# Transformer block: two gated FFNs around gated recurrence and windowed attention

A Trainium2 kernel in Tile, and a series of changes to it. Each change is traced through the code, then its result is given.

The kernel takes 512 tokens of width 1024 through a gated feed-forward layer, a mixer that joins a gated linear recurrence with windowed attention, and a second feed-forward layer. Every weight chunk of `worder` is loaded by `SP.dma_start` and split by ScalarE and VectorE into a high and a low float32r half, and `mm3` sums three products of the halves in a PSUM bank. Work that must lag behind the matmuls is written as generators: `start` runs the first stage, and each `tick()` counts down the `yield` value that releases the next stage. Large SBUF tiles share the 15 slots of the `b8` tag, and `u1`, `u2` and `u3` share one slot per tag in `upool`. Dependencies follow the order in which the code emits reads and writes, so a tick count decides whether a write stands before its reader.

## The inputs

The reference program's inputs, by name, type and shape:

~~~text
x: float32 [1, 512, 1024]
ffn1_pre_g: float32 [1, 1024]
ffn1_w_gu: float32 [1, 1024, 5632]
ffn1_w_down: float32 [1, 2816, 1024]
ffn1_post_g: float32 [1, 1024]
mix_pre_g: float32 [1, 1024]
w_in: float32 [1, 1024, 5632]
conv_w: float32 [1, 4, 1024]
conv_b: float32 [1, 1024]
lru_w_a: float32 [1, 16, 64, 64]
lru_b_a: float32 [1, 1024]
lru_w_x: float32 [1, 16, 64, 64]
lru_b_x: float32 [1, 1024]
lru_lambda: float32 [1, 1024]
attn_sinks: float32 [1, 16]
w_proj_lru: float32 [1, 1024, 1024]
w_proj_attn: float32 [1, 1024, 1024]
w_out: float32 [1, 1024, 1024]
mix_post_g: float32 [1, 1024]
ffn2_pre_g: float32 [1, 1024]
ffn2_w_gu: float32 [1, 1024, 5632]
ffn2_w_down: float32 [1, 2816, 1024]
ffn2_post_g: float32 [1, 1024]
~~~

## The kernel

This version passes the check below.

~~~python
from contextlib import ExitStack
import concourse.bass as bass
import concourse.tile as tile
from concourse import mybir
from concourse.masks import make_identity
from concourse._compat import with_exitstack
F32 = mybir.dt.float32
F32R = mybir.dt.float32r
AF = mybir.ActivationFunctionType
ALU = mybir.AluOpType
AX = mybir.AxisListType
PSUM = bass.MemoryType.PSUM
DRAM = bass.MemoryType.DRAM
P = 128
LRU_LAG = (2, 2)
ATT_LAG = (3, 2)
TAILS = (6, 7, 5)
FEATURE_LAG = {"b1": (3, 3, 3, 3), "b2": (3, 3, 3, 4)}
ATT_GATES, ATT_Q1 = (2, 3, 4, 5, 6, 7), (0, 1)
T = 512
NT = T // P
D = 1024
KD = D // P
FF = 2816
KF = FF // P
EPS = 1e-6
NH = 16
NKV = 4
HD = 64
SQRT_2_PI = 0.7978845608028654
GELU_C = 0.044715
@with_exitstack
def hybrid_block_kernel(ctx, tc, x, gains, gu1, dn1, w_x, w_gate, w_qkv, w_gl, w_ga, w_pl, w_pa,
                        w_o, gu2, dn2, vecs, bd, sinks, rope, mask, out):
    nc = tc.nc
    V, A, G, PE, SP = nc.vector, nc.scalar, nc.gpsimd, nc.tensor, nc.sync
    const = ctx.enter_context(tc.tile_pool(name="const", bufs=1))
    upool = ctx.enter_context(tc.tile_pool(name="upool", bufs=1))
    big = ctx.enter_context(tc.tile_pool(name="big", bufs=15))
    rawp = ctx.enter_context(tc.tile_pool(name="rawp", bufs=3))
    t4p = ctx.enter_context(tc.tile_pool(name="t4p", bufs=5))
    t2p = ctx.enter_context(tc.tile_pool(name="t2p", bufs=10))
    small = ctx.enter_context(tc.tile_pool(name="small", bufs=8))
    psum = ctx.enter_context(tc.tile_pool(name="psum", bufs=8, space=PSUM))
    dram = ctx.enter_context(tc.tile_pool(name="dram", bufs=1, space=DRAM))
    def bank(name):
        return psum.tile([P, 512], F32, name=name, tag="bank")
    def t4(name, dtype=F32):
        return t4p.tile([P, 1024], dtype, name=name, tag="t4")
    def t2(name, dtype=F32):
        return t2p.tile([P, 512], dtype, name=name, tag="t2")
    def b8(name, shape, dtype=F32):
        return big.tile(shape, dtype, name=name, tag="b8")
    def sm(name, n=1):
        return small.tile([P, n], F32, name=name, tag=f"sm{n}")
    worder = []
    for gu, dn in ((gu1, dn1), (gu2, dn2)):
        worder += [gu[j, i] for j in range(KF) for i in range(2)]
        worder += [dn[c] for c in range(KF)]
        if gu is gu1:
            worder += [w_x[c] for c in range(4)] + [w_qkv[0, i] for i in range(4)]
            worder += [w_x[c] for c in range(4, 8)] + [w_qkv[1, i] for i in range(4)]
            worder += [w_gate[c] for c in range(8)] + [w_qkv[2, i] for i in range(4)]
            worder += [w[c] for c in range(8) for w in (w_gl, w_pl)]
            worder += [w[c] for c in range(8) for w in (w_ga, w_pa)]
            worder += [w_o[c] for c in range(8)]
    AHEAD = 2
    RAHEAD = 3
    raws = []
    wready = []
    wdma = []
    wpos = [0]
    def wload(upto):
        while len(raws) < min(upto, len(worder)):
            n = len(raws)
            raw = rawp.tile([P, 1024], F32, name=f"wraw{n}", tag="wraw")
            wdma.append(SP.dma_start(raw, worder[n]))
            raws.append(raw)
    def wsplit(upto):
        while len(wready) < min(upto, len(worder)):
            n = len(wready)
            w = b8(f"w{n}", [P, 2, 1024], F32R)
            A.copy(w[:, 0, :], raws[n])
            V.tensor_tensor(out=w[:, 1, :], in0=raws[n], in1=w[:, 0, :].bitcast(F32),
                            op=ALU.subtract)
            wready.append((w[:, 0, :], w[:, 1, :]))
            wload(n + 1 + RAHEAD)
    def wget():
        i = wpos[0]
        wpos[0] += 1
        wsplit(i + 1 + AHEAD)
        return wready[i]
    live = []
    def start(gen):
        n = next(gen, None)
        if n is not None:
            live.append([gen, n])
    def tick():
        for item in list(live):
            item[1] -= 1
            if item[1] <= 0:
                n = next(item[0], None)
                if n is None:
                    live.remove(item)
                else:
                    item[1] = n
    def mm3(o, ah, al, bh, bl, start, stop):
        PE.matmul(o, lhsT=ah, rhs=bh, start=start, stop=False)
        PE.matmul(o, lhsT=ah, rhs=bl, start=False, stop=False)
        PE.matmul(o, lhsT=al, rhs=bh, start=False, stop=stop)
    def gain_pair(i, n, name):
        t = b8(name, [P, 2, D])
        for j in range(n):
            (SP if name == "g_pre1" else A).dma_start(t[:, j, :], gains[i + j].partition_broadcast(P))
        return t[:, 0, :], t[:, 1, :]
    xv = x.rearrange("(t p) d -> t p d", p=P)
    ov = out.rearrange("(t p) d -> t p d", p=P)
    xin = []
    for t in range(NT):
        xt = b8(f"x_{t}", [P, 2, D])
        SP.dma_start(xt[:, 0, :], xv[t])
        xin.append(xt)
        if t == 0:
            g_pre = gain_pair(0, 1, "g_pre1")[0]
        if t >= 1:
            wload(t)
    ident = const.tile([P, P], F32, name="ident")
    make_identity(nc, ident)
    mhalf = const.tile([P, 1], F32, name="mhalf")
    G.memset(mhalf, -0.5)
    def rstd(ms, name):
        r = sm(name)
        G.tensor_tensor(out=r, in0=ms, in1=mhalf, op=ALU.pow)
        return r
    def new_u(name):
        uh = upool.tile([P, KD, T], F32R, name=f"{name}h", tag="uh")
        ul = upool.tile([P, KD, T], F32R, name=f"{name}l", tag="ul")
        return uh, ul
    def normalise(h, un, t, g, name):
        ms = sm(f"{name}ms{t}")
        A.activation(un, h, AF.Square, scale=1.0 / 32.0, accum_out=ms)
        me = sm(f"{name}me{t}")
        V.tensor_scalar_add(me, ms, EPS)
        r = rstd(me, f"{name}r{t}")
        V.scalar_tensor_tensor(out=un, in0=h, scalar=r, in1=g, op0=ALU.mult, op1=ALU.mult)
        return un
    def to_features(un, t, u, name):
        uh, ul = u
        for half in range(2):
            b = bank(f"{name}tp{t}{half}")
            for i in range(4):
                k = 4 * half + i
                PE.transpose(out=b[:, i * P:(i + 1) * P], in_=un[:, k * P:(k + 1) * P], identity=ident)
            bv = b.rearrange("p (k t) -> p k t", k=4)
            sl = (slice(None), slice(4 * half, 4 * half + 4), slice(t * P, (t + 1) * P))
            A.copy(uh[sl], bv)
            V.tensor_tensor(out=ul[sl], in0=bv, in1=uh[sl].bitcast(F32), op=ALU.subtract)
    def post_norm(banks, t, g, rh, scale, name, dst=None):
        ms2 = sm(f"{name}ps{t}", 2)
        res, h = rh[:, 0, :], rh[:, 1, :]
        junk = t4(f"{name}sq{t}")
        cols = (slice(0, 512), slice(512, 1024))
        for i in range(2):
            A.activation(junk[:, cols[i]], banks[i], AF.Square, scale=1.0 / 32.0, accum_out=ms2[:, i:i + 1])
            V.scalar_tensor_tensor(out=h[:, cols[i]], in0=banks[i], scalar=scale, in1=g[:, cols[i]],
                                   op0=ALU.mult, op1=ALU.mult)
        me = sm(f"{name}pe{t}")
        V.tensor_scalar(out=me, in0=ms2[:, 0:1], scalar1=ms2[:, 1:2], scalar2=EPS, op0=ALU.add, op1=ALU.add)
        r = rstd(me, f"{name}pr{t}")
        if dst is None:
            V.scalar_tensor_tensor(out=h, in0=h, scalar=r, in1=res, op0=ALU.mult, op1=ALU.add)
            return h
        for i in range(2):
            V.scalar_tensor_tensor(out=h[:, cols[i]], in0=h[:, cols[i]], scalar=r, in1=res[:, cols[i]],
                                   op0=ALU.mult, op1=ALU.add)
            (SP if i == 0 else A).dma_start(dst[:, cols[i]], h[:, cols[i]])
    def feat_chunk(b, w, u, tok):
        wh, wl = w
        for k in range(KD):
            ks = slice(k * P, (k + 1) * P)
            mm3(b[:, tok], wh[:, ks], wl[:, ks], u[0][:, k, tok], u[1][:, k, tok], k == 0, k == KD - 1)
    ALL = slice(0, T)
    HALVES = (slice(0, T // 2), slice(T // 2, T))
    def first_four(u, name, done):
        first = []
        for i in range(4):
            first.append((wget(), bank(f"{name}{i}")))
        for tok in HALVES:
            for i, (w, b) in enumerate(first):
                feat_chunk(b, w, u, tok)
                tick()
                if tok is HALVES[1]:
                    done(i, b)
    def split_chunk(p, ph, pl, i):
        A.copy(ph[:, i, :], p[:, i, :])
        V.tensor_tensor(out=pl[:, i, :], in0=p[:, i, :], in1=ph[:, i, :].bitcast(F32), op=ALU.subtract)
    def gate_up(u, name):
        ps = []
        sp = []
        def split(c):
            if c % 4 == 0:
                sp.append((b8(f"{name}ph{c // 4}", [P, 4, T], F32R), b8(f"{name}pl{c // 4}", [P, 4, T], F32R)))
            split_chunk(ps[c // 4], *sp[-1], c % 4)
        def chunk(c):
            if c + 2 < KF and c >= 2:
                split(c + 2)
            return sp[c // 4]
        def tail(j, bg, bu):
            if j % 4 == 0:
                ps.append(b8(f"{name}p{j // 4}", [P, 4, T]))
            s = t2(f"{name}s{j}")
            A.activation(s, bg, AF.Tanh, scale=0.5)
            V.scalar_tensor_tensor(out=s, in0=s, scalar=1.0, in1=bg, op0=ALU.add, op1=ALU.mult)
            V.scalar_tensor_tensor(out=ps[-1][:, j % 4, :], in0=s, scalar=0.5, in1=bu, op0=ALU.mult, op1=ALU.mult)
        bs = []
        def done(i, b):
            bs.append(b)
            if i % 2 == 1:
                tail(i // 2, bs[i - 1], b)
        first_four(u, f"{name}f", done)
        for j in range(2, KF):
            bb = []
            for i in range(2):
                w = wget()
                b = bank(f"{name}g{j}{i}")
                feat_chunk(b, w, u, ALL)
                tick()
                bb.append(b)
            tail(j, *bb)
            if j >= KF - 4:
                split(j - KF + 4)
        return chunk
    def token_out(chunk, n, epilogue, name, tail_n):
        banks = {}
        def block(t, c, w, half):
            ph, pl = chunks[c]
            ts_ = slice(t * P, (t + 1) * P)
            if (t, half) not in banks:
                banks[t, half] = bank(f"{name}o{t}{half}")
            ns = slice(half * 512, (half + 1) * 512)
            mm3(banks[t, half], ph[:, c % 4, ts_], pl[:, c % 4, ts_], w[0][:, ns], w[1][:, ns], c == 0, c == n - 1)
        chunks = {}
        tail = []
        for c in range(n):
            w = wget()
            chunks[c] = chunk(c)
            if c < n - tail_n:
                for t in range(NT):
                    for half in range(2):
                        block(t, c, w, half)
                tick()
            else:
                tail.append((c, w))
        for t in range(NT):
            for half in range(2):
                for c, w in tail:
                    block(t, c, w, half)
            start(epilogue(t, (banks[t, 0], banks[t, 1])))
            tick()
    def boundary(src, dst, g_post, g_pre, u, scale, name):
        rhs = []
        def residual():
            t = len(rhs)
            if t < NT:
                rh = b8(f"{name}rh{t}", [P, 2, D])
                A.dma_start(rh[:, 0, :], src[t])
                rhs.append(rh)
        residual()
        residual()
        def epilogue(t, banks):
            residual()
            h = post_norm(banks, t, g_post, rhs[t], scale, f"{name}q", dst[t] if g_pre is None else None)
            if g_pre is None:
                return
            un = normalise(h, t4(f"{name}un{t}"), t, g_pre, f"{name}n")
            A.dma_start(dst[t], h)
            yield FEATURE_LAG[name][t]
            to_features(un, t, u, f"{name}n")
        return epilogue
    u1 = new_u("u1")
    def first_norm(t):
        un = normalise(xin[t][:, 0, :], xin[t][:, 1, :], t, g_pre, "n1")
        if t >= 2:
            yield t - 1
        to_features(un, t, u1, "n1")
    for t in range(NT):
        start(first_norm(t))
        if t < 2:
            wsplit(t + 1)
    chunk1 = gate_up(u1, "f1")
    g_post, g_pre = gain_pair(1, 2, "g_b1")
    u2 = new_u("u2")
    hs = [dram.tile([P, D], F32, name=f"h_spill{t}") for t in range(NT)]
    token_out(chunk1, KF, boundary(xv, hs, g_post, g_pre, u2, 0.5, "b1"), "f1", TAILS[0])
    vec = const.tile([P, 8, KD], F32, name="vec")
    sink = const.tile([P, NH], F32, name="sink")
    cs = const.tile([P, 2, NT, HD // 2], F32, name="cs")
    msk = const.tile([P, 2 * P], F32, name="msk")
    with tc.issue_after(wdma[2 * KF].ins):
        SP.dma_start(vec, vecs)
        SP.dma_start(sink, sinks.partition_broadcast(P))
        SP.dma_start(cs, rope)
        SP.dma_start(msk, mask)
    hb = const.tile([P, 2, KD], F32, name="hb")
    V.tensor_scalar_mul(hb, vec[:, 5:7, :], 0.5)
    lam = vec[:, 7, :]
    sp = const.tile([P, KD], F32, name="sp")
    z = const.tile([P, KD], F32, name="z")
    q2 = const.tile([P, KD], F32, name="q2")
    A.activation(z, lam, AF.Abs)
    A.activation(z, z, AF.Exp, scale=-1.0)
    V.tensor_scalar_add(q2, z, 2.0)
    V.reciprocal(q2, q2)
    V.tensor_tensor(out=z, in0=z, in1=q2, op=ALU.mult)
    V.tensor_tensor(out=q2, in0=z, in1=z, op=ALU.mult)
    V.tensor_scalar_mul(sp, q2, 1.0 / 17.0)
    for d in range(15, 1, -2):
        V.scalar_tensor_tensor(out=sp, in0=sp, scalar=1.0 / d, in1=q2, op0=ALU.add, op1=ALU.mult)
    V.scalar_tensor_tensor(out=sp, in0=sp, scalar=1.0, in1=z, op0=ALU.add, op1=ALU.mult)
    V.tensor_scalar(out=z, in0=lam, scalar1=-1.0, scalar2=0.0, op0=ALU.mult, op1=ALU.max)
    V.scalar_tensor_tensor(out=sp, in0=sp, scalar=2.0, in1=z, op0=ALU.mult, op1=ALU.add)
    nsp = const.tile([P, KD], F32, name="nsp")
    V.tensor_scalar_mul(nsp, sp, -4.0)
    bdt = []
    for i in range(2):
        raw = t4(f"bdraw{i}")
        A.dma_start(raw, bd[i])
        t = b8(f"bd{i}", [P, 2, D], F32R)
        A.copy(t[:, 0, :], raw)
        V.tensor_tensor(out=t[:, 1, :], in0=raw, in1=t[:, 0, :].bitcast(F32), op=ALU.subtract)
        bdt.append(t)
    def lru_chunk(c, b, a4, m4, bx4, last):
        i = c % 4
        xc = t2(f"xc{c}")
        A.activation(xc, b, AF.Identity, scale=vec[:, 3, c:c + 1], bias=vec[:, 4, c:c + 1])
        for s in range(1, 4):
            V.scalar_tensor_tensor(out=xc[:, s:], in0=b[:, :T - s], scalar=vec[:, 3 - s, c:c + 1], in1=xc[:, s:],
                                   op0=ALU.mult, op1=ALU.add)
        xh, xl = t2(f"xch{c}", F32R), t2(f"xcl{c}", F32R)
        A.copy(xh, xc)
        V.tensor_tensor(out=xl, in0=xc, in1=xh.bitcast(F32), op=ALU.subtract)
        yield LRU_LAG[c // 4]
        cb = slice(c * P, (c + 1) * P)
        br, bi = bank(f"r{c}"), bank(f"i{c}")
        mm3(br, bdt[0][:, 0, cb], bdt[0][:, 1, cb], xh, xl, True, True)
        mm3(bi, bdt[1][:, 0, cb], bdt[1][:, 1, cb], xh, xl, True, True)
        tr = t2(f"tr{c}")
        A.activation(tr, br, AF.Tanh, scale=0.5, bias=hb[:, 0, c:c + 1])
        ti = bx4[:, i, :]
        A.activation(ti, bi, AF.Tanh, scale=0.5, bias=hb[:, 1, c:c + 1])
        V.scalar_tensor_tensor(out=ti, in0=ti, scalar=1.0, in1=xc, op0=ALU.add, op1=ALU.mult)
        A.activation(a4[:, i, :], tr, AF.Exp, scale=nsp[:, c:c + 1], bias=nsp[:, c:c + 1])
        A.activation(tr, tr, AF.Tanh, scale=nsp[:, c:c + 1], bias=nsp[:, c:c + 1])
        A.activation(m4[:, i, :], a4[:, i, :], AF.Square)
        V.scalar_tensor_tensor(out=m4[:, i, :], in0=m4[:, i, :], scalar=1.0, in1=tr, op0=ALU.add, op1=ALU.mult)
        if not last:
            return
        yield 1
        V.tensor_scalar_min(m4, m4, 0.0)
        A.activation(m4, m4, AF.Sqrt, scale=-0.25)
        for i in range(4):
            yield 1
            V.tensor_tensor(out=bx4[:, i, :], in0=bx4[:, i, :], in1=m4[:, i, :], op=ALU.mult)
            V.tensor_tensor_scan(out=m4[:, i, :], data0=a4[:, i, :], data1=bx4[:, i, :], initial=0.0,
                                 op0=ALU.mult, op1=ALU.add)
    hl = []
    def x_group(gi):
        a4, m4, bx4 = (b8(f"{n}{gi}", [P, 4, T]) for n in ("la", "lm", "lb"))
        hl.append(m4)
        cr = range(4 * gi, 4 * gi + 4)
        if gi == 0:
            first_four(u2, "x", lambda c, b: start(lru_chunk(c, b, a4, m4, bx4, c == cr[-1])))
        else:
            for c in cr:
                w = wget()
                b = bank(f"x{c}")
                feat_chunk(b, w, u2, ALL)
                tick()
                start(lru_chunk(c, b, a4, m4, bx4, c == cr[-1]))
    def qkv_group(gi, unit=lambda i: None):
        bs = [bank(f"qkv{gi}_{t}") for t in range(NT)]
        for kk in range(4):
            wh, wl = wget()
            for t in range(NT):
                for k2 in range(2):
                    k = 2 * kk + k2
                    ns = slice(k2 * 512, (k2 + 1) * 512)
                    ts_ = slice(t * P, (t + 1) * P)
                    mm3(bs[t], u2[0][:, k, ts_], u2[1][:, k, ts_], wh[:, ns], wl[:, ns], k == 0, k == KD - 1)
            tick()
            unit(kk)
        return bs
    def rotate(b, n, t, name):
        zv = b[:, :n * HD].rearrange("p (h e) -> p h e", e=HD // 2)
        sh = [P, 2 * n, HD // 2]
        za, zb = t2(f"{name}a"), t2(f"{name}b")
        av = za[:, :n * HD].rearrange("p (h e) -> p h e", e=HD // 2)
        bv = zb[:, :n * HD].rearrange("p (h e) -> p h e", e=HD // 2)
        V.tensor_tensor(out=av, in0=zv, in1=cs[:, 0, t:t + 1, :].broadcast_to(sh), op=ALU.mult)
        V.tensor_tensor(out=bv, in0=zv, in1=cs[:, 1, t:t + 1, :].broadcast_to(sh), op=ALU.mult)
        a5 = av.rearrange("p (h two) e -> p h two e", two=2)
        b5 = bv.rearrange("p (h two) e -> p h two e", two=2)
        G.tensor_tensor(out=a5[:, :, 0, :], in0=a5[:, :, 0, :], in1=b5[:, :, 1, :], op=ALU.subtract)
        G.tensor_tensor(out=a5[:, :, 1, :], in0=a5[:, :, 1, :], in1=b5[:, :, 0, :], op=ALU.add)
        return za[:, :n * HD].rearrange("p (h e) -> p h e", e=HD)
    def kv_tile(b, t, kp, vt):
        ko = rotate(b, NKV, t, f"ko{t}")
        ks = t4(f"ks{t}", F32R).rearrange("p (s g u e) -> p s g u e", s=2, g=NKV, u=2)
        kb = ko.rearrange("p g (u e) -> p g u e", u=1).broadcast_to([P, NKV, 2, HD])
        A.copy(ks[:, 0], kb)
        V.tensor_tensor(out=ks[:, 1], in0=kb, in1=ks[:, 0].bitcast(F32), op=ALU.subtract)
        vv = b[:, NKV * HD:].rearrange("p (g e) -> p g e", e=HD)
        A.copy(vt[:, t, :, 0, :], vv)
        V.tensor_tensor(out=vt[:, t, :, 1, :], in0=vv, in1=vt[:, t, :, 0, :].bitcast(F32), op=ALU.subtract)
        yield 1 + t
        for s in range(2):
            b = bank(f"kt{t}{s}")
            for g in range(NKV):
                PE.transpose(out=b[:, g * P:(g + 1) * P],
                             in_=ks[:, s, g].rearrange("p u e -> p (u e)").bitcast(F32), identity=ident)
            for i in range(2):
                bv = b[:, 2 * i * P:(2 * i + 2) * P].rearrange("p (g k) -> p g k", g=2)
                if s == 0:
                    A.copy(kp[i][:, s, t], bv)
                else:
                    V.tensor_copy(kp[i][:, s, t], bv)
    def q_tile(b, t, gi, qt):
        qo = rotate(b, 8, t, f"qo{gi}{t}")
        qs = t4(f"qs{gi}{t}", F32R).rearrange("p (h s e) -> p h s e", h=8, s=2)
        A.copy(qs[:, :, 0, :], qo)
        V.tensor_tensor(out=qs[:, :, 1, :], in0=qo, in1=qs[:, :, 0, :].bitcast(F32), op=ALU.subtract)
        yield 1 + t
        for half in range(2):
            b = bank(f"qtp{gi}{t}{half}")
            for i in range(4):
                PE.transpose(out=b[:, i * P:(i + 1) * P],
                             in_=qs[:, 4 * half + i].rearrange("p s e -> p (s e)").bitcast(F32), identity=ident)
            bv = b.rearrange("p (h k) -> p h k", h=4)
            dst = qt[t // 2][:, t % 2, 4 * half:4 * half + 4, :]
            if half == 0:
                A.copy(dst, bv)
            else:
                V.tensor_copy(dst, bv)
    def attend(g, n, qt, kp, vt, y):
        nm = f"at{g}{n}"
        nk = 1 if n == 0 else 2
        W = nk * P
        tiles = slice(n - nk + 1, n + 1)
        s = t4(f"{nm}s")[:, :4 * W].rearrange("p (h w) -> p h w", h=4)
        mk = msk[:, 2 * P - W:].rearrange("p (o w) -> p o w", o=1).broadcast_to([P, 2, W])
        for half in range(2):
            b = bank(f"{nm}b{half}")
            for i in range(2):
                q = qt[n // 2][:, n % 2, (g % 2) * 4 + 2 * half + i, :]
                o = b[:, i * W:(i + 1) * W].rearrange("p (a k) -> p a k", a=nk)
                for sgn in range(2):
                    PE.matmul(o, lhsT=q, rhs=kp[g // 2][:, sgn, tiles, g % 2, :], start=sgn == 0, stop=sgn == 1)
            V.scalar_tensor_tensor(out=s[:, 2 * half:2 * half + 2, :],
                                   in0=b[:, :2 * W].rearrange("p (h w) -> p h w", h=2), scalar=HD ** -0.5, in1=mk,
                                   op0=ALU.mult, op1=ALU.add)
        sk = sink[:, 4 * g:4 * g + 4]
        mx = sm(f"{nm}m", 4)
        V.reduce_max(mx, s, axis=AX.X)
        V.tensor_tensor(out=mx, in0=mx, in1=sk, op=ALU.max)
        es = sm(f"{nm}e", 4)
        V.tensor_tensor(out=es, in0=sk, in1=mx, op=ALU.subtract)
        V.tensor_scalar_mul(mx, mx, -1.0)
        ss = sm(f"{nm}ss", 4)
        for j in range(4):
            A.activation(s[:, j, :], s[:, j, :], AF.Exp, bias=mx[:, j:j + 1], accum_out=ss[:, j:j + 1])
        A.activation(es, es, AF.Exp)
        V.tensor_tensor(out=ss, in0=ss, in1=es, op=ALU.add)
        V.reciprocal(ss, ss)
        G.tensor_tensor(out=s, in0=s, in1=ss.rearrange("p (h o) -> p h o", o=1).broadcast_to([P, 4, W]), op=ALU.mult)
        yield ATT_LAG[0]
        pt = []
        for kb in range(nk):
            b = bank(f"{nm}t{kb}")
            for j in range(4):
                PE.transpose(out=b[:, j * P:(j + 1) * P], in_=s[:, j, kb * P:(kb + 1) * P], identity=ident)
            ph, pl = t2(f"{nm}ph{kb}", F32R), t2(f"{nm}pl{kb}", F32R)
            A.copy(ph, b)
            V.tensor_tensor(out=pl, in0=b, in1=ph.bitcast(F32), op=ALU.subtract)
            pt.append((ph, pl))
        yield ATT_LAG[1]
        o = bank(f"{nm}o")
        for kb in range(nk):
            v = vt[:, n - nk + 1 + kb, g].rearrange("p s e -> p (s e)")
            for i in range(2):
                PE.matmul(o, lhsT=v, rhs=pt[kb][i], start=kb + i == 0, stop=kb + i == nk)
        r = g % 2
        own, oth = slice(HD * r, HD * r + HD), slice(HD * (1 - r), HD * (1 - r) + HD)
        tmp = t2(f"{nm}c")
        A.copy(tmp[own, :], o[oth, :])
        V.tensor_tensor(out=y[own, :, n * P:(n + 1) * P], in0=o[own, :].rearrange("p (h q) -> p h q", h=4),
                        in1=tmp[own, :].rearrange("p (h q) -> p h q", h=4), op=ALU.add)
    yl = []
    def gate_chunk(c):
        w = wget()
        b = bank(f"gt{c}")
        feat_chunk(b, w, u2, ALL)
        if c % 4 == 0:
            yl.append((b8(f"ylh{c}", [P, 4, T], F32R), b8(f"yll{c}", [P, 4, T], F32R)))
        p = t2(f"gp{c}")
        A.activation(p, b, AF.Square)
        V.scalar_tensor_tensor(out=p, in0=p, scalar=1.0 / GELU_C, in1=b, op0=ALU.add, op1=ALU.mult)
        A.activation(p, p, AF.Tanh, scale=SQRT_2_PI * GELU_C)
        V.scalar_tensor_tensor(out=p, in0=p, scalar=1.0, in1=b, op0=ALU.add, op1=ALU.mult)
        V.scalar_tensor_tensor(out=p, in0=p, scalar=0.5, in1=hl[c // 4][:, c % 4, :], op0=ALU.mult, op1=ALU.mult)
        yh, yo = yl[-1]
        A.copy(yh[:, c % 4, :], p)
        V.tensor_tensor(out=yo[:, c % 4, :], in0=p, in1=yh[:, c % 4, :].bitcast(F32), op=ALU.subtract)
        tick()
    def sig_gate(c, src, name):
        w = wget()
        b = bank(f"{name}g{c}")
        feat_chunk(b, w, u2, ALL)
        s = t2(f"{name}s{c}")
        A.activation(s, b, AF.Tanh, scale=0.5)
        tick()
        wh, wl = wget()
        b = bank(f"{name}p{c}")
        for k in range(KD):
            ks = slice(k * P, (k + 1) * P)
            sh, sl = src[k // 4]
            mm3(b, wh[:, ks], wl[:, ks], sh[:, k % 4, :], sl[:, k % 4, :], k == 0, k == KD - 1)
        tick()
        return s, b
    x_group(0)
    bs = qkv_group(0)
    kp = [b8(f"kp{i}", [P, 2, NT, 2, P], F32R) for i in range(2)]
    vt = b8("vt", [P, NT, NKV, 2, HD], F32R)
    for t in range(NT):
        start(kv_tile(bs[t], t, kp, vt))
    x_group(1)
    def q_group(gi, unit=lambda i: None):
        bs = qkv_group(1 + gi, unit)
        qt = [b8(f"qt{gi}{i}", [P, 2, 8, P], F32R) for i in range(2)]
        for t in range(NT):
            start(q_tile(bs[t], t, gi, qt))
        return qt
    q0 = q_group(0)
    y0 = b8("ya0", [P, 4, T])
    todo = [(g, n) for n in range(NT) for g in range(2)]
    def next_attend(*a):
        if todo:
            g, n = todo.pop(0)
            start(attend(g, n, q0 if g < 2 else q1, kp, vt, y0 if g < 2 else y1))
    for c in range(KD):
        gate_chunk(c)
        if c in ATT_GATES:
            next_attend()
    q1 = q_group(1, lambda i: next_attend() if i in ATT_Q1 else None)
    y1 = b8("ya1", [P, 4, T])
    ya = []
    def split_y(src, name):
        d = b8(f"{name}h", [P, 4, T], F32R), b8(f"{name}l", [P, 4, T], F32R)
        ya.append(d)
        for i in range(4):
            split_chunk(src, *d, i)
            yield 1
    m1 = []
    todo += [(g, n) for n in range(NT) for g in range(2, 4)]
    for c in range(KD):
        s, b = sig_gate(c, yl, "gl")
        if c % 4 == 0:
            m1.append(b8(f"m1{c}", [P, 4, T]))
        V.scalar_tensor_tensor(out=m1[-1][:, c % 4, :], in0=s, scalar=1.0, in1=b, op0=ALU.add, op1=ALU.mult)
        if c == 2:
            start(split_y(y0, "ya0"))
        next_attend()
        if c % 2 == 1:
            next_attend()
    while live:
        tick()
    start(split_y(y1, "ya1"))
    while live:
        tick()
    mg = []
    for c in range(KD):
        s, b = sig_gate(c, ya, "ga")
        if c % 4 == 0:
            mg.append((b8(f"mgh{c}", [P, 4, T], F32R), b8(f"mgl{c}", [P, 4, T], F32R)))
        V.scalar_tensor_tensor(out=s, in0=s, scalar=1.0, in1=b, op0=ALU.add, op1=ALU.mult)
        V.tensor_tensor(out=s, in0=s, in1=m1[c // 4][:, c % 4, :], op=ALU.add)
        mh, ml = mg[-1]
        A.mul(mh[:, c % 4, :], s, 0.5)
        V.scalar_tensor_tensor(out=ml[:, c % 4, :], in0=s, scalar=0.5, in1=mh[:, c % 4, :].bitcast(F32),
                               op0=ALU.mult, op1=ALU.subtract)
    g_post, g_pre = gain_pair(3, 2, "g_b2")
    u3 = new_u("u3")
    hs2 = [dram.tile([P, D], F32, name=f"h2_spill{t}") for t in range(NT)]
    token_out(lambda c: mg[c // 4], KD, boundary(hs, hs2, g_post, g_pre, u3, 1.0, "b2"), "wo", TAILS[1])
    chunk2 = gate_up(u3, "f2")
    g_post, _ = gain_pair(5, 1, "g_b3")
    token_out(chunk2, KF, boundary(hs2, ov, g_post, None, None, 0.5, "b3"), "f2", TAILS[2])
_VECS = ["conv_b", "lru_b_a", "lru_b_x", "lru_lambda"]
def _layout(inputs):
    import numpy as np
    c = np.ascontiguousarray
    f = {k: np.asarray(v)[0] for k, v in inputs.items()}
    a = {}
    a["x"] = c(f["x"])
    a["gains"] = np.stack([f[n] for n in ("ffn1_pre_g", "ffn1_post_g", "mix_pre_g", "mix_post_g",
                                          "ffn2_pre_g", "ffn2_post_g")])
    def gu(w):
        return c(w.reshape(KD, P, 2, KF, P).transpose(3, 2, 1, 0, 4).reshape(KF, 2, P, D))
    def chunks(w):
        return c(w.reshape(KD, P, KD, P).transpose(2, 1, 0, 3).reshape(KD, P, D))
    a["gu1"], a["dn1"] = gu(f["ffn1_w_gu"]), c(f["ffn1_w_down"].reshape(KF, P, D))
    w = f["w_in"]
    a["w_x"], a["w_gate"] = chunks(w[:, D:2 * D]), chunks(w[:, :D])
    qkv = np.stack([w[:, 3072:3584], w[:, 2048:2560], w[:, 2560:3072]])
    a["w_qkv"] = c(qkv.reshape(3, 4, 2, P, 512).transpose(0, 1, 3, 2, 4).reshape(3, 4, P, 1024))
    a["w_gl"], a["w_ga"] = chunks(w[:, 3584:4608]), chunks(w[:, 4608:])
    a["w_pl"] = chunks(f["w_proj_lru"])
    wa = f["w_proj_attn"].reshape(2, 2, 4, HD, D).transpose(0, 2, 1, 3, 4).reshape(D, D)
    a["w_pa"] = chunks(wa)
    a["w_o"] = c(f["w_out"].reshape(KD, P, D))
    a["gu2"], a["dn2"] = gu(f["ffn2_w_gu"]), c(f["ffn2_w_down"].reshape(KF, P, D))
    vec = [f["conv_w"][i] for i in range(4)] + [f[n] for n in _VECS]
    a["vecs"] = c(np.stack(vec).reshape(8, KD, P).transpose(2, 0, 1))
    bd = np.zeros((2, 2, HD, KD, 2, HD), np.float32)
    wb = np.stack([f["lru_w_a"], f["lru_w_x"]]).reshape(2, KD, 2, HD, HD)
    for r in range(2):
        bd[:, r, :, :, r, :] = wb[:, :, r].transpose(0, 2, 1, 3)
    a["bd"] = bd.reshape(2, P, D)
    a["sinks"] = f["attn_sinks"]
    half = HD // 2
    inv = (10000.0 ** (-np.arange(half) / half)).astype(np.float32)
    ang = np.arange(T, dtype=np.float32)[:, None] * inv[None, :]
    a["rope"] = c(np.stack([np.cos(ang), np.sin(ang)]).astype(np.float32).reshape(2, NT, P, half).transpose(2, 0, 1, 3))
    qi, si = np.arange(P)[:, None], np.arange(2 * P)[None, :]
    a["mask"] = np.where((si > qi) & (si <= qi + P), 0.0, -1e30).astype(np.float32)
    return a
_OUTS = [((1, 512, 1024), "float32")]
def kernel(**inputs):
    import numpy as _np
    import concourse.bacc as _bacc
    import concourse.tile as _tile
    from concourse import mybir as _mybir
    from concourse.bass_utils import run_bass_kernel_spmd as _run
    nc = _bacc.Bacc("TRN2", target_bir_lowering=False, num_devices=1)
    arrays, args = {}, []
    for name, a in _layout(inputs).items():
        arrays[f"in_{name}_dram"] = a
        args.append(nc.dram_tensor(f"in_{name}_dram", a.shape, _mybir.dt.from_np(a.dtype), kind="ExternalInput").ap())
    shape, dtype = _OUTS[0]
    o = nc.dram_tensor("out_0_dram", shape, _mybir.dt.from_np(_np.dtype(dtype)), kind="ExternalOutput").ap()
    args.append(o[0])
    with _tile.TileContext(nc, schedule_with_timeline_sim=True) as tc:
        hybrid_block_kernel(tc, *args)
    r = _run(nc, [arrays], core_ids=[0])
    return r.results[0]["out_0_dram"]
~~~

## The check

Each version is built for the chip and then run in the instruction-level simulator with its race detector on. The run must end, and the outputs must be finite and agree with the reference within bounds. A version can fail by a data race (a PSUM bank conflict among them), a semaphore race, a deadlock, NaN or inf, wrong values, a read of memory that it has not written, or a refusal by the build. The simulator fills memory that was never written with NaN and refuses most reads of bytes that still belong to an earlier tile. Tile gives a tile its slot at its first write; tiles of one tag take their slots in the order in which the code first writes them, while other ready work may be reordered; a deadlock over slots is found when the kernel is built.

## Change 1, to the kernel above

~~~diff
--- before.py
+++ after.py
@@ -12,11 +12,11 @@
 PSUM = bass.MemoryType.PSUM
 DRAM = bass.MemoryType.DRAM
 P = 128
-LRU_LAG = (2, 2)
-ATT_LAG = (3, 2)
-TAILS = (6, 7, 5)
-FEATURE_LAG = {"b1": (3, 3, 3, 3), "b2": (3, 3, 3, 4)}
-ATT_GATES, ATT_Q1 = (2, 3, 4, 5, 6, 7), (0, 1)
+Y0, Y1 = 2, 2
+W0, W1 = 3, 2
+TA = (6, 6, 5)
+TF = {"b1": (3, 3, 3, 3), "b2": (3, 3, 3, 4)}
+AT0, AT1 = (2, 3, 4, 5, 6, 7), (0, 1)
 T = 512
 NT = T // P
 D = 1024
@@ -230,7 +230,7 @@
             if j >= KF - 4:
                 split(j - KF + 4)
         return chunk
-    def token_out(chunk, n, epilogue, name, tail_n):
+    def token_out(chunk, n, epilogue, name, TAIL):
         banks = {}
         def block(t, c, w, half):
             ph, pl = chunks[c]
@@ -244,7 +244,7 @@
         for c in range(n):
             w = wget()
             chunks[c] = chunk(c)
-            if c < n - tail_n:
+            if c < n - TAIL:
                 for t in range(NT):
                     for half in range(2):
                         block(t, c, w, half)
@@ -274,7 +274,7 @@
                 return
             un = normalise(h, t4(f"{name}un{t}"), t, g_pre, f"{name}n")
             A.dma_start(dst[t], h)
-            yield FEATURE_LAG[name][t]
+            yield TF[name][t]
             to_features(un, t, u, f"{name}n")
         return epilogue
     u1 = new_u("u1")
@@ -291,7 +291,7 @@
     g_post, g_pre = gain_pair(1, 2, "g_b1")
     u2 = new_u("u2")
     hs = [dram.tile([P, D], F32, name=f"h_spill{t}") for t in range(NT)]
-    token_out(chunk1, KF, boundary(xv, hs, g_post, g_pre, u2, 0.5, "b1"), "f1", TAILS[0])
+    token_out(chunk1, KF, boundary(xv, hs, g_post, g_pre, u2, 0.5, "b1"), "f1", TA[0])
     vec = const.tile([P, 8, KD], F32, name="vec")
     sink = const.tile([P, NH], F32, name="sink")
     cs = const.tile([P, 2, NT, HD // 2], F32, name="cs")
@@ -339,7 +339,7 @@
         xh, xl = t2(f"xch{c}", F32R), t2(f"xcl{c}", F32R)
         A.copy(xh, xc)
         V.tensor_tensor(out=xl, in0=xc, in1=xh.bitcast(F32), op=ALU.subtract)
-        yield LRU_LAG[c // 4]
+        yield Y1 if c >= 4 else Y0
         cb = slice(c * P, (c + 1) * P)
         br, bi = bank(f"r{c}"), bank(f"i{c}")
         mm3(br, bdt[0][:, 0, cb], bdt[0][:, 1, cb], xh, xl, True, True)
@@ -472,7 +472,7 @@
         V.tensor_tensor(out=ss, in0=ss, in1=es, op=ALU.add)
         V.reciprocal(ss, ss)
         G.tensor_tensor(out=s, in0=s, in1=ss.rearrange("p (h o) -> p h o", o=1).broadcast_to([P, 4, W]), op=ALU.mult)
-        yield ATT_LAG[0]
+        yield W0
         pt = []
         for kb in range(nk):
             b = bank(f"{nm}t{kb}")
@@ -482,7 +482,7 @@
             A.copy(ph, b)
             V.tensor_tensor(out=pl, in0=b, in1=ph.bitcast(F32), op=ALU.subtract)
             pt.append((ph, pl))
-        yield ATT_LAG[1]
+        yield W1
         o = bank(f"{nm}o")
         for kb in range(nk):
             v = vt[:, n - nk + 1 + kb, g].rearrange("p s e -> p (s e)")
@@ -548,9 +548,9 @@
             start(attend(g, n, q0 if g < 2 else q1, kp, vt, y0 if g < 2 else y1))
     for c in range(KD):
         gate_chunk(c)
-        if c in ATT_GATES:
+        if c in AT0:
             next_attend()
-    q1 = q_group(1, lambda i: next_attend() if i in ATT_Q1 else None)
+    q1 = q_group(1, lambda i: next_attend() if i in AT1 else None)
     y1 = b8("ya1", [P, 4, T])
     ya = []
     def split_y(src, name):
@@ -590,10 +590,10 @@
     g_post, g_pre = gain_pair(3, 2, "g_b2")
     u3 = new_u("u3")
     hs2 = [dram.tile([P, D], F32, name=f"h2_spill{t}") for t in range(NT)]
-    token_out(lambda c: mg[c // 4], KD, boundary(hs, hs2, g_post, g_pre, u3, 1.0, "b2"), "wo", TAILS[1])
+    token_out(lambda c: mg[c // 4], KD, boundary(hs, hs2, g_post, g_pre, u3, 1.0, "b2"), "wo", TA[1])
     chunk2 = gate_up(u3, "f2")
     g_post, _ = gain_pair(5, 1, "g_b3")
-    token_out(chunk2, KF, boundary(hs2, ov, g_post, None, None, 0.5, "b3"), "f2", TAILS[2])
+    token_out(chunk2, KF, boundary(hs2, ov, g_post, None, None, 0.5, "b3"), "f2", TA[2])
 _VECS = ["conv_b", "lru_b_a", "lru_b_x", "lru_lambda"]
 def _layout(inputs):
     import numpy as np
~~~

This change renames the lag, tail and attention-schedule constants, selects the LRU lag by a comparison on `c`, and sets the tail of the `w_o` pass to 6 where it was 7. Two things are to be checked: whether each renamed constant reaches its use with the meaning it had, and whether the `b8` slots suffice for the weights, `mg` and residual tiles live during that pass.

`TF` keeps the dictionary of `FEATURE_LAG`, `W0` and `W1` keep 3 and 2, and `AT0` and `AT1` keep their tuples. `yield Y1 if c >= 4 else Y0` gives 2 for `c` 0 to 7, as `LRU_LAG[c // 4]` did. `TAIL` is distinct from the list `tail`, and `Y0` from `y0`. Only `TA[1]` differs: with `n` 8, chunks 0 and 1 are the head and 2 to 7 the tail. `while live:` emptied the list before the `ga` loop, so the added head `tick()` moves nothing. Each name keeps its meaning.

After the last `wget`, the `b8` tag carries four `mg` tiles, `g_b2`, `rhs[0]`, `rhs[1]`, six tail weights and two weights split ahead by `AHEAD = 2`. The sum is 4 + 1 + 2 + 6 + 2 = 15, which is `bufs=15`. `rhs[2]`, requested in `epilogue(0)` and first read in `epilogue(2)`, waits for `rhs[0]`. The readers of `rhs[0]`, namely `post_norm`, `normalise` and `A.dma_start(dst[t], h)`, need no further `b8` slot. `rhs[3]` follows `rhs[1]` likewise, so no wait closes a circle.

Verdict: it passes the check.

Result: the version passed the check.

## Change 2, on top of change 1

~~~diff
--- before.py
+++ after.py
@@ -16,7 +16,7 @@
 W0, W1 = 3, 2
 TA = (6, 6, 5)
 TF = {"b1": (3, 3, 3, 3), "b2": (3, 3, 3, 4)}
-AT0, AT1 = (2, 3, 4, 5, 6, 7), (0, 1)
+AT0, AT1 = (1, 2,  3, 4, 5, 6,7), ()
 T = 512
 NT = T // P
 D = 1024
~~~

This change calls `next_attend` after gate chunks 1 to 7 and no longer calls it inside `q_group(1)`. Two things are to be checked: whether the `q_tile` transposes have written the part of `q0` that each `attend` reads when it starts, and whether every `attend` that writes `y0` has run its last stage before `split_y` reads the chunks of `y0`.

`q_tile` yields `1 + t` and each `gate_chunk` ends in one `tick()`, so the `q0` parts of token tiles 0 to 3 are emitted in the ticks of gate chunks 0 to 3. `AT0` starts `(0, 0)` and `(1, 0)` after chunks 1 and 2, `(0, 1)` after 3, and so on to `(0, 3)` after 7. Every part read is already written, so the first place holds.

Seven calls leave `(1, 3)` in `todo`, and `AT1` is empty. It starts at the `next_attend()` that closes `c == 0` of the `gl` loop, with lags 3 and 2, so its last stage needs five ticks. Each `sig_gate` ticks twice: `c == 1` gives ticks 1 and 2, and `c == 2` gives 3 and 4.

Then `start(split_y(y0, "ya0"))` emits `A.copy(ph[:, i, :], p[:, i, :])` for chunk 0 over all 512 columns. Tick 5, in `c == 3`, is what emits the write of `y0[64:128, :, 384:512]`. The read precedes it in code order, so it takes bytes that still belong to an earlier tile of that `b8` slot.

Verdict: it reads memory that it has not written, or goes out of bounds.

Result: the version read memory that it had not written, or went out of bounds.

~~~text
RuntimeError: Attempt to read data for sbuf tensor ya0_3544 (id: 357) accessed memory that's potentially conflicting with
  - w86_3679 (line 53, id: 370)
~~~

## Change 3, on top of change 1

~~~diff
--- before.py
+++ after.py
@@ -566,7 +566,7 @@
         if c % 4 == 0:
             m1.append(b8(f"m1{c}", [P, 4, T]))
         V.scalar_tensor_tensor(out=m1[-1][:, c % 4, :], in0=s, scalar=1.0, in1=b, op0=ALU.add, op1=ALU.mult)
-        if c == 2:
+        if c == 0:
             start(split_y(y0, "ya0"))
         next_attend()
         if c % 2 == 1:
~~~

This change starts `split_y(y0, "ya0")` after the first `sig_gate` of the `gl` loop instead of the third. Two things are to be checked: whether every `attend` that writes `y0` has run its last stage before `split_y` reads it, and whether the 15 `b8` slots can hold `ya0h` and `ya0l` from that point beside the other live tiles.

The eighth `attend` of `y0`, `(1, 3)`, is started by `q_group(1)` after the tick of `kk` 1, since `AT1` is `(0, 1)`. Its lags `W0` and `W1` add to 5 ticks. `kk` 2 and 3 give ticks 1 and 2. The first `sig_gate` of the `gl` loop gives tick 3, which runs its transposes, and tick 4.

`split_y` now starts there. Its first stage emits `A.copy(ph[:, i, :], p[:, i, :])` for chunk 0 over all 512 columns and 128 partitions. `(0, 3)`, one tick older, ran its last stage at tick 4, but `(1, 3)` writes `y0[64:128, :, 384:512]` only in the first tick of `c == 1`. No write stands before the read for that block, so the read finds bytes still owned by an earlier holder of the `b8` slot.

Slots are not short: four `yl` tiles, `kp[1]`, `vt`, two of `q1`, `y0`, one `m1` and the new pair make 12, and three weights fit beside them in 15.

Verdict: it reads memory that it has not written, or goes out of bounds.

Result: the version read memory that it had not written, or went out of bounds.

~~~text
RuntimeError: Attempt to read data for sbuf tensor ya0_3544 (id: 357) accessed memory that's potentially conflicting with
  - w87_3731 (line 53, id: 373)
~~~

## Change 4, on top of change 1

~~~diff
--- before.py
+++ after.py
@@ -12,11 +12,8 @@
 PSUM = bass.MemoryType.PSUM
 DRAM = bass.MemoryType.DRAM
 P = 128
-Y0, Y1 = 2, 2
-W0, W1 = 3, 2
-TA = (6, 6, 5)
-TF = {"b1": (3, 3, 3, 3), "b2": (3, 3, 3, 4)}
-AT0, AT1 = (2, 3, 4, 5, 6, 7), (0, 1)
+Y0, Y1 = 2, 1
+AT0, AT1 = (1, 2,  4, 5, 7), (0,1,3)
 T = 512
 NT = T // P
 D = 1024
@@ -81,8 +78,7 @@
             n = len(wready)
             w = b8(f"w{n}", [P, 2, 1024], F32R)
             A.copy(w[:, 0, :], raws[n])
-            V.tensor_tensor(out=w[:, 1, :], in0=raws[n], in1=w[:, 0, :].bitcast(F32),
-                            op=ALU.subtract)
+            V.tensor_tensor(out=w[:, 1, :], in0=raws[n], in1=w[:, 0, :].bitcast(F32), op=ALU.subtract)
             wready.append((w[:, 0, :], w[:, 1, :]))
             wload(n + 1 + RAHEAD)
     def wget():
@@ -158,22 +154,22 @@
     def post_norm(banks, t, g, rh, scale, name, dst=None):
         ms2 = sm(f"{name}ps{t}", 2)
         res, h = rh[:, 0, :], rh[:, 1, :]
-        junk = t4(f"{name}sq{t}")
-        cols = (slice(0, 512), slice(512, 1024))
         for i in range(2):
-            A.activation(junk[:, cols[i]], banks[i], AF.Square, scale=1.0 / 32.0, accum_out=ms2[:, i:i + 1])
-            V.scalar_tensor_tensor(out=h[:, cols[i]], in0=banks[i], scalar=scale, in1=g[:, cols[i]],
-                                   op0=ALU.mult, op1=ALU.mult)
+            A.activation(h[:, i * 512:(i + 1) * 512], banks[i], AF.Square, scale=1.0 / 32.0,
+                         accum_out=ms2[:, i:i + 1])
         me = sm(f"{name}pe{t}")
         V.tensor_scalar(out=me, in0=ms2[:, 0:1], scalar1=ms2[:, 1:2], scalar2=EPS, op0=ALU.add, op1=ALU.add)
         r = rstd(me, f"{name}pr{t}")
+        for i in range(2):
+            sl = slice(i * 512, (i + 1) * 512)
+            V.scalar_tensor_tensor(out=h[:, sl], in0=banks[i], scalar=r, in1=g[:, sl], op0=ALU.mult, op1=ALU.mult)
+            if dst is not None:
+                V.scalar_tensor_tensor(out=h[:, sl], in0=h[:, sl], scalar=scale, in1=res[:, sl],
+                                       op0=ALU.mult, op1=ALU.add)
+                (SP if i == 0 else A).dma_start(dst[:, sl], h[:, sl])
         if dst is None:
-            V.scalar_tensor_tensor(out=h, in0=h, scalar=r, in1=res, op0=ALU.mult, op1=ALU.add)
-            return h
-        for i in range(2):
-            V.scalar_tensor_tensor(out=h[:, cols[i]], in0=h[:, cols[i]], scalar=r, in1=res[:, cols[i]],
-                                   op0=ALU.mult, op1=ALU.add)
-            (SP if i == 0 else A).dma_start(dst[:, cols[i]], h[:, cols[i]])
+            V.scalar_tensor_tensor(out=h, in0=h, scalar=scale, in1=res, op0=ALU.mult, op1=ALU.add)
+        return h
     def feat_chunk(b, w, u, tok):
         wh, wl = w
         for k in range(KD):
@@ -230,7 +226,7 @@
             if j >= KF - 4:
                 split(j - KF + 4)
         return chunk
-    def token_out(chunk, n, epilogue, name, TAIL):
+    def token_out(chunk, n, epilogue, name, TAIL=5):
         banks = {}
         def block(t, c, w, half):
             ph, pl = chunks[c]
@@ -274,7 +270,7 @@
                 return
             un = normalise(h, t4(f"{name}un{t}"), t, g_pre, f"{name}n")
             A.dma_start(dst[t], h)
-            yield TF[name][t]
+            yield 3
             to_features(un, t, u, f"{name}n")
         return epilogue
     u1 = new_u("u1")
@@ -291,7 +287,7 @@
     g_post, g_pre = gain_pair(1, 2, "g_b1")
     u2 = new_u("u2")
     hs = [dram.tile([P, D], F32, name=f"h_spill{t}") for t in range(NT)]
-    token_out(chunk1, KF, boundary(xv, hs, g_post, g_pre, u2, 0.5, "b1"), "f1", TA[0])
+    token_out(chunk1, KF, boundary(xv, hs, g_post, g_pre, u2, 0.5, "b1"), "f1")
     vec = const.tile([P, 8, KD], F32, name="vec")
     sink = const.tile([P, NH], F32, name="sink")
     cs = const.tile([P, 2, NT, HD // 2], F32, name="cs")
@@ -472,7 +468,7 @@
         V.tensor_tensor(out=ss, in0=ss, in1=es, op=ALU.add)
         V.reciprocal(ss, ss)
         G.tensor_tensor(out=s, in0=s, in1=ss.rearrange("p (h o) -> p h o", o=1).broadcast_to([P, 4, W]), op=ALU.mult)
-        yield W0
+        yield 2
         pt = []
         for kb in range(nk):
             b = bank(f"{nm}t{kb}")
@@ -482,7 +478,7 @@
             A.copy(ph, b)
             V.tensor_tensor(out=pl, in0=b, in1=ph.bitcast(F32), op=ALU.subtract)
             pt.append((ph, pl))
-        yield W1
+        yield 1
         o = bank(f"{nm}o")
         for kb in range(nk):
             v = vt[:, n - nk + 1 + kb, g].rearrange("p s e -> p (s e)")
@@ -566,7 +562,7 @@
         if c % 4 == 0:
             m1.append(b8(f"m1{c}", [P, 4, T]))
         V.scalar_tensor_tensor(out=m1[-1][:, c % 4, :], in0=s, scalar=1.0, in1=b, op0=ALU.add, op1=ALU.mult)
-        if c == 2:
+        if c == 0:
             start(split_y(y0, "ya0"))
         next_attend()
         if c % 2 == 1:
@@ -590,10 +586,10 @@
     g_post, g_pre = gain_pair(3, 2, "g_b2")
     u3 = new_u("u3")
     hs2 = [dram.tile([P, D], F32, name=f"h2_spill{t}") for t in range(NT)]
-    token_out(lambda c: mg[c // 4], KD, boundary(hs, hs2, g_post, g_pre, u3, 1.0, "b2"), "wo", TA[1])
+    token_out(lambda c: mg[c // 4], KD, boundary(hs, hs2, g_post, g_pre, u3, 1.0, "b2"), "wo")
     chunk2 = gate_up(u3, "f2")
     g_post, _ = gain_pair(5, 1, "g_b3")
-    token_out(chunk2, KF, boundary(hs2, ov, g_post, None, None, 0.5, "b3"), "f2", TA[2])
+    token_out(chunk2, KF, boundary(hs2, ov, g_post, None, None, 0.5, "b3"), "f2")
 _VECS = ["conv_b", "lru_b_a", "lru_b_x", "lru_lambda"]
 def _layout(inputs):
     import numpy as np
@@ -648,7 +644,7 @@
     shape, dtype = _OUTS[0]
     o = nc.dram_tensor("out_0_dram", shape, _mybir.dt.from_np(_np.dtype(dtype)), kind="ExternalOutput").ap()
     args.append(o[0])
-    with _tile.TileContext(nc, schedule_with_timeline_sim=True) as tc:
+    with _tile.TileContext(nc) as tc:
         hybrid_block_kernel(tc, *args)
     r = _run(nc, [arrays], core_ids=[0])
     return r.results[0]["out_0_dram"]
~~~

This change reschedules the `attend` calls with shorter lags, starts `split_y(y0, "ya0")` at `c == 0`, reorders `post_norm`, uses tail 5 throughout, and drops the timeline-sim scheduling option. Two things are to be checked: whether `post_norm` can keep both banks until `r` exists and still give the same `h`, and whether all of `y0` is written before `split_y` reads it.

In `post_norm` the `AF.Square` passes use `h` as scratch and give both sums for `r`. VectorE then writes bank times `r` times `g` over it, and afterwards multiplies by `scale` and adds `res`. The version it starts from applied `scale` first and `r` last, so the product is the same. Computing `r` takes no new bank, so keeping two banks until then blocks nothing. The first place holds.

Eight `attend` calls write `y0`. `AT0` starts five, and `AT1` starts the others after the ticks of `kk` 0, 1 and 3. So `(1, 3)` starts after the last tick of `q_group(1)`, with lags 2 and 1. The two ticks of `sig_gate` at `c == 0` bring it to its transposes and leave one more to wait.

`start(split_y(y0, "ya0"))` follows at once and reads chunk 0 of `y0` over all columns. `y0[64:128, :, 384:512]` is written one tick later, in `c == 1`. With the read first in code order, nothing delays it, and it meets bytes that still belong to an earlier `b8` tile.

Verdict: it reads memory that it has not written, or goes out of bounds.

Result: the version read memory that it had not written, or went out of bounds.

~~~text
RuntimeError: Attempt to read data for sbuf tensor ya0_3542 (id: 353) accessed memory that's potentially conflicting with
  - w85_3597 (line 50, id: 359)
~~~

## Change 5, on top of change 1

~~~diff
--- before.py
+++ after.py
@@ -12,10 +12,10 @@
 PSUM = bass.MemoryType.PSUM
 DRAM = bass.MemoryType.DRAM
 P = 128
-Y0, Y1 = 2, 2
+Y0, Y1 = 2, 1
 W0, W1 = 3, 2
-TA = (6, 6, 5)
-TF = {"b1": (3, 3, 3, 3), "b2": (3, 3, 3, 4)}
+TA = (5, 5, 5)
+TF = 4
 AT0, AT1 = (2, 3, 4, 5, 6, 7), (0, 1)
 T = 512
 NT = T // P
@@ -81,8 +81,7 @@
             n = len(wready)
             w = b8(f"w{n}", [P, 2, 1024], F32R)
             A.copy(w[:, 0, :], raws[n])
-            V.tensor_tensor(out=w[:, 1, :], in0=raws[n], in1=w[:, 0, :].bitcast(F32),
-                            op=ALU.subtract)
+            V.tensor_tensor(out=w[:, 1, :], in0=raws[n], in1=w[:, 0, :].bitcast(F32), op=ALU.subtract)
             wready.append((w[:, 0, :], w[:, 1, :]))
             wload(n + 1 + RAHEAD)
     def wget():
@@ -158,22 +157,22 @@
     def post_norm(banks, t, g, rh, scale, name, dst=None):
         ms2 = sm(f"{name}ps{t}", 2)
         res, h = rh[:, 0, :], rh[:, 1, :]
-        junk = t4(f"{name}sq{t}")
-        cols = (slice(0, 512), slice(512, 1024))
         for i in range(2):
-            A.activation(junk[:, cols[i]], banks[i], AF.Square, scale=1.0 / 32.0, accum_out=ms2[:, i:i + 1])
-            V.scalar_tensor_tensor(out=h[:, cols[i]], in0=banks[i], scalar=scale, in1=g[:, cols[i]],
-                                   op0=ALU.mult, op1=ALU.mult)
+            A.activation(h[:, i * 512:(i + 1) * 512], banks[i], AF.Square, scale=1.0 / 32.0,
+                         accum_out=ms2[:, i:i + 1])
         me = sm(f"{name}pe{t}")
         V.tensor_scalar(out=me, in0=ms2[:, 0:1], scalar1=ms2[:, 1:2], scalar2=EPS, op0=ALU.add, op1=ALU.add)
         r = rstd(me, f"{name}pr{t}")
+        for i in range(2):
+            sl = slice(i * 512, (i + 1) * 512)
+            V.scalar_tensor_tensor(out=h[:, sl], in0=banks[i], scalar=r, in1=g[:, sl], op0=ALU.mult, op1=ALU.mult)
+            if dst is not None:
+                V.scalar_tensor_tensor(out=h[:, sl], in0=h[:, sl], scalar=scale, in1=res[:, sl],
+                                       op0=ALU.mult, op1=ALU.add)
+                (SP if i == 0 else A).dma_start(dst[:, sl], h[:, sl])
         if dst is None:
-            V.scalar_tensor_tensor(out=h, in0=h, scalar=r, in1=res, op0=ALU.mult, op1=ALU.add)
-            return h
-        for i in range(2):
-            V.scalar_tensor_tensor(out=h[:, cols[i]], in0=h[:, cols[i]], scalar=r, in1=res[:, cols[i]],
-                                   op0=ALU.mult, op1=ALU.add)
-            (SP if i == 0 else A).dma_start(dst[:, cols[i]], h[:, cols[i]])
+            V.scalar_tensor_tensor(out=h, in0=h, scalar=scale, in1=res, op0=ALU.mult, op1=ALU.add)
+        return h
     def feat_chunk(b, w, u, tok):
         wh, wl = w
         for k in range(KD):
@@ -274,7 +273,7 @@
                 return
             un = normalise(h, t4(f"{name}un{t}"), t, g_pre, f"{name}n")
             A.dma_start(dst[t], h)
-            yield TF[name][t]
+            yield TF
             to_features(un, t, u, f"{name}n")
         return epilogue
     u1 = new_u("u1")
@@ -648,7 +647,7 @@
     shape, dtype = _OUTS[0]
     o = nc.dram_tensor("out_0_dram", shape, _mybir.dt.from_np(_np.dtype(dtype)), kind="ExternalOutput").ap()
     args.append(o[0])
-    with _tile.TileContext(nc, schedule_with_timeline_sim=True) as tc:
+    with _tile.TileContext(nc) as tc:
         hybrid_block_kernel(tc, *args)
     r = _run(nc, [arrays], core_ids=[0])
     return r.results[0]["out_0_dram"]
~~~

This change sets the `to_features` lag to 4 for all token tiles, all tails to 5 and `Y1` to 1, reorders `post_norm`, and drops the timeline-sim scheduling option. Two things are to be checked: whether `to_features` has written every column of `u2` and `u3` that `first_four` reads before each read, and whether `post_norm` gives the same `h` while holding both banks until `r` exists.

`HALVES[0]` covers columns 0 to 255, token tiles 0 and 1, and in `first_four` the first `feat_chunk` stands before the first `tick()`. At its end `token_out` runs `start(epilogue(...))` and one `tick()` for each `t`. With `yield TF` at 4, token tile 0 counts 3, 2, 1, 0 and reaches `to_features` in the last of these ticks. Token tile 1 starts one turn later and still stands at 1.

No line between `token_out` and `x_group(0)` ticks. The first `feat_chunk` on `u2` therefore reads columns 128 to 255 of `u2h`, and `to_features` for token tile 1 is emitted only in the tick after that chunk. `upool` has `bufs=1`, so those bytes still belong to `u1h`, which held the slot before. On `u3`, `gate_up` repeats the fault, later in the program.

`post_norm` is not at fault: bank times `r` times `g`, then times `scale` plus `res`, is the same `h`, and forming `r` needs no further bank.

Verdict: it reads memory that it has not written, or goes out of bounds.

Result: the version read memory that it had not written, or went out of bounds.

~~~text
RuntimeError: Attempt to read data for sbuf tensor u2h_1723 (id: 153) accessed memory that's potentially conflicting with
  - u1h_104 (line 135, id: 16)
~~~
